# A change to a kernel

A Trainium2 kernel in Tile. Each change is traced through the code before it is run; then its result is given, and at the end why.

## The inputs

From the reference program:

~~~python
D_MODEL = 1024
BATCH = 1
SEQ = 1024
DEPTH = 2
N_A = DEPTH // 2
N_B = DEPTH - N_A
HEAD_DIM = 64
MIX_WIDTH = D_MODEL
MEM_HEADS = 4
MEM_WIDTH = MEM_HEADS * HEAD_DIM
MEM_LEN = 256
CONV_CH = MIX_WIDTH - MEM_WIDTH
CONV_K = 3
NSA_HEADS = CONV_CH // HEAD_DIM
NSA_KV_GROUPS = 2
NSA_HPG = NSA_HEADS // NSA_KV_GROUPS
N_BRANCH = 3
NSA_Q_WIDTH = NSA_HEADS * HEAD_DIM
NSA_GATE_WIDTH = NSA_HEADS * N_BRANCH
CMP_LEN = 32
CMP_STRIDE = 16
CMP_HIDDEN = 256
SEL_BLOCK = 64
SEL_TOPK = 16
N_LOCAL_SEL = 2
WINDOW = 512
Q_BLOCK = 128
REL_BUCKETS = 32
REL_MAX_DIST = 1024
FF_DIM = 4 * D_MODEL
EPS = 1e-6
NEG = -1e30
FORCE_SCORE = 1e4
kernel_name = "yoco_shortconv_nsa_hybrid"
_drawn_inputs = setup_inputs
def setup_inputs(seed: int = 0) -> dict:
    key = jax.random.key(seed)
    ks = jax.random.split(key, 22)
    def nrm(k, shape, scale):
        return jax.random.normal(k, shape, jnp.float32) * scale
    def gain(k, shape):
        return 1.0 + 0.1 * jax.random.normal(k, shape, jnp.float32)
    a_in = 3 * CONV_CH + MEM_WIDTH
    b_in = NSA_Q_WIDTH + NSA_GATE_WIDTH + MEM_WIDTH
    return {
        "x": nrm(ks[0], (BATCH, SEQ, D_MODEL), 1.0),
        "mem": nrm(ks[1], (BATCH, MEM_LEN, D_MODEL), 1.0),
        "mix_norm": gain(ks[2], (DEPTH, D_MODEL)),
        "a_w_in": nrm(ks[3], (N_A, D_MODEL, a_in), D_MODEL ** -0.5),
        "a_conv_w": nrm(ks[4], (N_A, CONV_K, CONV_CH), CONV_K ** -0.5),
        "b_w_in": nrm(ks[5], (N_B, D_MODEL, b_in), D_MODEL ** -0.5),
        "b_q_gain": gain(ks[6], (N_B, HEAD_DIM)),
        "kv_norm": gain(ks[7], (D_MODEL,)),
        "w_kv_shared": nrm(ks[8], (D_MODEL, 6 * NSA_KV_GROUPS * HEAD_DIM), D_MODEL ** -0.5),
        "k_gain": gain(ks[9], (N_BRANCH, HEAD_DIM)),
        "cmp_pos": nrm(ks[10], (2, CMP_LEN, HEAD_DIM), 0.1),
        "cmp_w1": nrm(ks[11], (2, CMP_LEN * HEAD_DIM, CMP_HIDDEN), (CMP_LEN * HEAD_DIM) ** -0.5),
        "cmp_w2": nrm(ks[12], (2, CMP_HIDDEN, HEAD_DIM), CMP_HIDDEN ** -0.5),
        "rel_bias": nrm(ks[13], (REL_BUCKETS, NSA_HEADS), 0.5),
        "mem_norm": gain(ks[14], (D_MODEL,)),
        "mem_w_kv": nrm(ks[15], (DEPTH, D_MODEL, 2 * MEM_WIDTH), D_MODEL ** -0.5),
        "mem_q_gain": gain(ks[16], (DEPTH, HEAD_DIM)),
        "mem_k_gain": gain(ks[17], (DEPTH, HEAD_DIM)),
        "w_out": nrm(ks[18], (DEPTH, MIX_WIDTH, D_MODEL), MIX_WIDTH ** -0.5),
        "mlp_norm": gain(ks[19], (DEPTH, D_MODEL)),
        "w_up": nrm(ks[20], (DEPTH, D_MODEL, FF_DIM), D_MODEL ** -0.5),
        "w_down": nrm(ks[21], (DEPTH, FF_DIM, D_MODEL), FF_DIM ** -0.5),
    }
def setup_inputs(seed=0):
    import zlib
    import numpy as np
    out = dict(_drawn_inputs(seed))
    spreads = {}
    factors = {'b_q_gain': 8.0,
     'kv_norm': 3.485,
     'k_gain': 8.0,
     'cmp_pos': 3.876,
     'mem_norm': 7.456,
     'mem_q_gain': 8.0,
     'mem_k_gain': 8.0}
    for name, (base, spread) in spreads.items():
        noise = np.random.default_rng([zlib.crc32(name.encode()), seed]).standard_normal(out[name].shape)
        drawn = base * np.exp(spread * noise) if base else spread * noise
        out[name] = __import__('jax').numpy.asarray(drawn.astype(out[name].dtype))
    for name, factor in factors.items():
        out[name] = (out[name] * factor).astype(out[name].dtype)
    return out
~~~

## The kernel

This version passes the check below. Parts that the changes do not touch are left out, as marked.

~~~python
import heapq
import math
from contextlib import ExitStack
import concourse.bass as bass
import concourse.tile as tile
from concourse import mybir
from concourse._compat import with_exitstack
F32 = mybir.dt.float32
F32R = mybir.dt.float32r
AF = mybir.ActivationFunctionType
OP = mybir.AluOpType
AX = mybir.AxisListType
S, D = 1024, 1024
ORDER = 'uUKccccMddddqQ', 'uUKccccMddddQq'
P2 = [0, 0, 1, 0, 5, 1, 2, 2, 2, 1, 1, 2, 0, 1]
# ... lines 16 to 21 stand in the diff
SS, SW, PT, MMB, LG, TR, WB, TM, RR, MS = 4, 4, 2, 3, 2, 2, 3, 5, 5, 3
CH = 512
KT = D // 128
HD = 64
EPS = 1e-6
BIG = 2.0 ** 100
N_STRIP, N_WSTRIP, N_CSTRIP = 1024, 128, 120
XA = N_STRIP + 127
XB = N_WSTRIP + 127
NY = 127
XC = 16 * NY
WP = XA + XB
# ... lines 34 to 43 left out
class Issue:
    HOP = 0.2
    def __init__(self):
        self.now = 0.0
        self.held = {e: [] for e in "AVP"}
        self.threads = []
    def pe(self, cost):
        self.now += cost
    def chain(self, *ops, at=None):
        t = self.now if at is None else max(at, self.now)
        t += self.HOP
        for engine, cost in ops:
            held = self.held[engine]
            while held and held[0][1] < self.now:
                held.pop(0)
            i = 0
            while i < len(held) and held[i][0] < t + cost:
                t = max(t, held[i][1])
                i += 1
            t += cost
            held.insert(i, (t - cost, t))
            t += self.HOP
        return t
# ... lines 67 to 70 left out
    def run(self, main):
        last = [main, 0.0, False]
# ... lines 73 to 99 left out
def mmc(n):
    return (n if n >= 256 else 4 * n) / 2400
def vc(n):
    return 0.07 + n / 960
def ac(n):
    return 0.2 + n / 1200
@with_exitstack
def trunk(ctx: ExitStack, tc: tile.TileContext, a, out):
    nc = tc.nc
    consts = ctx.enter_context(tc.tile_pool(name="consts", bufs=1))
    lo = ctx.enter_context(tc.tile_pool(name="lo", bufs=1))
    sb = ctx.enter_context(tc.tile_pool(name="sb", bufs=1))
    psum = ctx.enter_context(tc.tile_pool(name="psum", bufs=1, space=bass.MemoryType.PSUM))
    dram = ctx.enter_context(tc.tile_pool(name="dram", bufs=1, space=bass.MemoryType.DRAM))
    def home(tag):
        return lo if tag in ("ks", "kw", "qs", "ptH", "ptL") else sb
    V, ACT, POOL, PE, DMA, LD = nc.vector, nc.scalar, nc.gpsimd, nc.tensor, nc.sync, nc.gpsimd
# ... lines 117 to 125 left out
    ACT.activation(half, half, AF.Copy, scale=ones)
# ... lines 127 to 138 left out
    def scratch(name, shape, dt=F32):
        return dram.tile(shape, dt, name=name)
# ... lines 141 to 151 left out
    mkd = [[scratch(f"mkd{l}_{t}", [128, 2, 256]) for t in range(2)] for l in range(2)]
# ... lines 153 to 156 left out
    iss = Issue()
    chain, spawn = iss.chain, iss.spawn
    def tmp(name="tmp"):
        return sb.tile([128, CH], F32, name=name, tag="tmp", bufs=TM)
    class Banks:
        def __init__(self, tag, n):
            self.tag, self.n, self.free = tag, n, [0.0] * n
        def get(self):
            yield lambda: bool(self.free)
            yield heapq.heappop(self.free)
            return psum.tile([128, 512], F32, name=self.tag, tag=self.tag, bufs=self.n)
        def put(self, t):
            heapq.heappush(self.free, t)
    class Room:
        def __init__(self, tag, n, shape):
            self.tag, self.n, self.shape = tag, n, shape
        def get(self, shape=None, dt=F32, keep=0):
            yield lambda: self.left > keep
            self.left -= 1
            return self.tile(shape, dt)
        def tile(self, shape=None, dt=F32):
            return sb.tile(shape or self.shape, dt, name=self.tag, tag=self.tag, bufs=self.n)
        def put(self, k=1):
            self.left += k
    def room(tag, n, shape):
        r = Room(tag, n, shape)
        r.left = n
        return r
    raws = room("raw", 2, [128, 2, CH])
    sss, sws = room("ss", SS, [128, 1088]), room("sw", SW, [128, 640])
    evs = room("ev", 2, [128, 256])
    mm, lgb, trb, pvb = Banks("mm", MMB), Banks("lg", LG), Banks("tr", TR), Banks("pv", 1)
    class Flag:
        def __init__(self, t=None):
            self.t = t
        def wait(self):
            yield lambda: self.t is not None
            yield self.t
    def split(src, H, L):
        ACT.activation(H, src, AF.Copy)
        V.tensor_tensor(L, src, f(H), op=OP.subtract)
    def three(ps, wH, wL, xH, xL, start, stop):
        PE.matmul(ps, wH, xH, start=start, stop=False)
# ... lines 200 to 220 stand in the diff
            split_done[n] = (H, L, chain(("A", ac(w)), ("V", vc(w)), at=t))
# ... lines 222 to 229 stand in the diff
    class Tiles(list):
        pass
    def dense(n, hs, evac, is_late=False, nk=KT, ntok=CH):
        ps = yield from mm.get()
        for k in range(nk):
            if k % 4 == 0:
                H, L = yield from w_get(n + k // 4)
            yield lambda: len(hs) > k and hs[k] is not None
            yield hs[k][2]
            three(ps[:, :ntok], H[:, k % 4], L[:, k % 4], hs[k][0], hs[k][1], k == 0, k == nk - 1)
            iss.pe(3 * mmc(ntok))
        r = evac(ps)
        if is_late:
            late(r)
        else:
            mm.put(r if isinstance(r, float) else (yield from r))
    def token_r(sq, rhs, nv, scale, at, npart=128, ntok=CH):
        nt = ntok // 128
        yield at
        ps = yield from trb.get()
# ... lines 250 to 253 left out
        ms = sb.tile([128, 8], F32, name="ms", tag="ms", bufs=MS)
        V.tensor_scalar(ms[:, :nt * nv], ps[:, :nt * nv], scale, EPS, op0=OP.mult, op1=OP.add)
        r = sb.tile([128, 8], F32, name="r", tag="rr", bufs=RR)
        POOL.tensor_tensor(r[:, :nt * nv], ms[:, :nt * nv], half[:, :nt * nv], op=OP.pow)
        t = chain(("V", 0.1))
        trb.put(t)
        return r, chain(("P", 0.4 + 0.17 * nt * nv), at=t)
    def bcast_r(r, at, ntok=CH):
        nt = ntok // 128
        yield at
        ps = yield from trb.get()
# ... lines 265 to 268 left out
    R, Hs = {}, {}
    def x_norm(key, xs, ntok=CH):
        acc = (yield from raws.get())[:, 0]
        for k in range(KT):
            x, t = yield from xs(k)
            yield t
            if k == 0:
                ACT.activation(acc[:, :ntok], x, AF.Square)
                t = chain(("A", ac(ntok)))
            else:
                q = tmp("sq")
# ... lines 280 to 284 left out
    def row_r(key, acc, t, ntok=CH):
        r, t = yield from token_r(acc, ones, 1, 1.0 / D, t, ntok=ntok)
        raws.put()
        ps = yield from bcast_r(r, t, ntok)
        rs = sb.tile([128, CH], F32, name="rs", tag="rs", bufs=2)
# ... lines 290 to 292 left out
        R[key] = (rs, t)
    def p_tile(k):
        return (lo.tile([128, CH], F32R, name="pH", tag="pH", bufs=8),
                lo.tile([128, CH], F32R, name="pL", tag="pL", bufs=8))
    def q_tile(k=0):
        return (lo.tile([128, CH], F32R, name="qH", tag="qH", bufs=8),
                lo.tile([128, CH], F32R, name="qL", tag="qL", bufs=8))
    def s_tiles():
        res = []
        for tag, w, bufs in (("ks", 4, 1), ("kw", 4, 1), ("vs", 2, 1), ("vw", 2, 1), ("T", 2, 2), ("T", 2, 2)):
# ... lines 303 to 313 left out
    def late_norm(key, xs, g0, tiles):
# ... lines 315 to 318 left out
        for k in range(KT):
            x, t = yield from xs(k)
            yield t
            H, L = tiles(k)
# ... lines 323 to 332 left out
    def x_scale(key, xs, rkey, g0, tiles, ntok=CH, pace=0.6):
        hs = Hs[key]
        yield lambda: rkey in R
        rs, t = R.pop(rkey) if rkey[0] != "b" else R[rkey]
        yield t
        for k in range(KT):
            x, t = yield from xs(k)
            yield t
            h = tmp("h")
            V.scalar_tensor_tensor(h[:, :ntok], x, prm[:, g0 + k:g0 + k + 1], rs[:, :ntok],
                                   op0=OP.mult, op1=OP.mult)
            H, L = tiles(k)
            split(h[:, :ntok], H[:, :ntok], L[:, :ntok])
            t = chain(("V", vc(ntok)), ("A", ac(ntok)), ("V", vc(ntok)))
            hs.append((H[:, :ntok], L[:, :ntok], t))
            yield iss.now + pace
        getattr(xs, "close", int)()
    RQ = {}
    def halves(ps, gcol, n):
        H, L = (sb.tile([128, CH], F32R, name=x, tag="tmp", bufs=TM)[:, :n] for x in ("hnH", "hnL"))
        ACT.activation(H, ps, AF.Copy, scale=gcol)
        V.scalar_tensor_tensor(L, ps, gcol, f(H), op0=OP.mult, op1=OP.subtract)
        return H, L
    def gain_only(ps, gcol, dst, key, done, rkey):
        rq = yield from raws.get()
        raw, q = rq[:, 0], rq[:, 1]
        t = iss.now
        if rkey is not None:
            yield lambda: rkey in R
            V.tensor_tensor(raw, ps, R[rkey][0], op=OP.mult)
            ps, t = raw, chain(("V", vc(CH)), at=R[rkey][1])
        ACT.activation(q, ps, AF.Square)
        o = halves(ps, gcol, CH)
        for i in range(2):
            DMA.dma_start(dst[:, i], f(o[i]))
        t0 = chain(("A", ac(CH)), at=t)
        t = chain(("A", ac(CH)), ("V", vc(CH)), at=t)
        def rest():
            r, t1 = yield from token_r(q, ind2, 2, 1.0 / HD, t0)
            raws.put()
            rqt = sb.tile([128, 16], F32, name="rq", tag="rq", bufs=4)
            POOL.tensor_copy(rqt[:, :8], r)
            POOL.tensor_scalar(rqt[:, 8:], r, -1.0, None, op0=OP.mult)
            RQ[key] = rqt
            done.t = max(chain(("P", 0.4), at=t1), t + 2.5)
        spawn(rest())
        return t
    def v_rows(ps, dst):
        vt = sb.tile([128, 4, 128], F32R, name="vt", tag="tmp", bufs=TM)
        src = ps.rearrange("p (h d) -> p h d", d=64)
        ACT.activation(vt[:, :, :64], src, AF.Copy)
        V.tensor_tensor(vt[:, :, 64:], src, f(vt)[:, :, :64], op=OP.subtract)
        DMA.dma_start(dst, f(vt))
        return chain(("A", ac(256)), ("V", vc(256)))
    def bias_setup():
        tab = consts.tile([33, 12], F32, name="tab")
        DMA.dma_start(tab, a["table"])
        tabs = consts.tile([33, 2, 12], F32R, name="tabs")
        split(tab, tabs[:, 0], tabs[:, 1])
        for j in range(NRV // 512):
            oh = lo.tile([33, 512], F32, name="oh", tag="ptH", bufs=PT)
            DMA.dma_start(oh, a["onehot"][:, 512 * j:512 * (j + 1)])
            yield iss.now + 4
            ohr = lo.tile([33, 512], F32R, name="ohr", tag="ptL", bufs=PT)
            ACT.activation(ohr, oh, AF.Copy)
            yield chain(("A", ac(512)))
            ps = yield from lgb.get()
            for i in range(2):
                PE.matmul(ps[:12, :], tabs[:, i], ohr, start=(i == 0), stop=(i == 1))
            iss.pe(0.43)
            rvs = sb.tile([12, 512], F32, name="rvs", tag="tmp", bufs=TM)
            ACT.activation(rvs, ps[:12, :], AF.Copy)
            lgb.put(chain(("A", ac(512))))
            DMA.dma_start(rvd[:, 512 * j:512 * (j + 1)], rvs)
        yield iss.now + 5
        for h in range(12):
            dst = skd[h][0:128 * (WP + 1)].rearrange("(p w) -> p w", w=WP + 1)[:, :WP]
            DMA.dma_start(dst, rvd[h:h + 1, :WP].to_broadcast([128, WP]))
            yield iss.now + 12
        for i in range(8):
            src = rvd[:, WP:WP + XC].rearrange("h (b y) -> b h y", y=NY)
            DMA.dma_start(tcd[16 * i:16 * (i + 1)], src[:, :, 7 - i:7 - i + N_CSTRIP])
            yield iss.now + 12
        z = tmp("z")[:, :128]
        POOL.memset(z, 0.0)
        for c in (31, 63):
            for hl in range(2):
                DMA.dma_start(kcd[:, hl, :, c], z[:64, :2])
            DMA.dma_start(vcd[:, c, :], z[:2, :])
    def mem_norm():
        xs = lo.tile([128, KT, 256], F32, name="memx", tag="ks", bufs=1)
        DMA.dma_start(xs, a["memT"])
        t0 = iss.now + 8
        def src(k):
            yield t0
            return xs[:, k], 0.0
        hH = lo.tile([128, KT, 256], F32R, name="memH", tag="kw", bufs=1)
        hL = [sb.tile([128, 4, 256], F32R, name="memL", tag="T", bufs=2) for _ in range(2)]
        yield from x_norm(("mem",), src, 256)
        yield from x_scale("mem", src, ("mem",), C_MEMG, lambda k: (hH[:, k], hL[k // 4][:, k % 4]), 256)
    FOUR = (mm, mm, lgb, lgb)
    def wide(hs, cols, evac, n, banks):
        kp = 512 // cols
        ps = []
        for b in banks:
            ps.append((yield from b.get())[:, :cols])
        for k in range(KT):
            if k % kp == 0:
                H, L = yield from w_get(n + k // kp, cols)
            yield lambda: len(hs) > k
            yield hs[k][2]
            for j in range(len(ps)):
                xH, xL = (x[:, 128 * j:128 * j + 128] for x in hs[k][:2])
                three(ps[j], xH, xL, H[:, k % kp], L[:, k % kp], k == 0, k == KT - 1)
                iss.pe(3 * mmc(cols))
                yield 0
        spawn(evac(ps, banks))
    def wide_units(m, key, cols, evac, w, banks=FOUR):
        kp = 512 // cols
        hs, ps = Hs[key], []
        def piece(k0, n):
            if k0 == 0:
                for b in banks:
                    ps.append((yield from b.get())[:, :cols])
            H, L = yield from w_get(n, cols)
            for k in range(k0, k0 + kp):
                yield lambda: len(hs) > k
                yield hs[k][2]
                for j in range(len(ps)):
                    xH, xL = (x[:, 128 * j:128 * j + 128] for x in hs[k][:2])
# ... lines 463 to 469 left out
    def heads(ps, banks, nh, gains, dsts, dones, more=None, rkey=None):
# ... lines 471 to 473 left out
        for _ in range(-(-len(ps) // per)):
# ... lines 475 to 480 left out
        rs, rt, ts = [], [], []
# ... lines 482 to 504 left out
        else:
            for i in range(nh // 2):
                rqt = sb.tile([128, 16], F32, name="rq", tag="rq", bufs=4)
                for j in range(0, len(ps), nb):
                    src = rt[j // nb].rearrange("p (j h) -> p j h", h=nh)[:, :, 2 * i:2 * i + 2]
                    for s, v in enumerate((1.0, -1.0)):
                        POOL.tensor_scalar(rqt[:, 8 * s + 2 * j:8 * s + 2 * (j + nb)].rearrange("p (j h) -> p j h", h=2),
                                           src, v, None, op0=OP.mult)
                RQ[rkey + (i,)] = rqt
        yield t
        for i in range(nh // 2):
# ... lines 516 to 520 left out
            t1 = chain(("A", ac(nt)), ("V", vc(nt)))
# ... lines 522 to 527 left out
    def memkv_units(l, flags):
# ... lines 529 to 531 left out
        def evac(ps, banks):
            def more(j):
                t = v_rows(ps[j][:, 256:], mvd[l][128 * j:128 * j + 128])
                dones[2].t = t + 2.5
                return t
            yield from heads(ps, banks, 4, [nmkg[:, l:l + 1]] * 2, mkd[l], dones, more)
        wide_units(m, "mem", 512, evac, a["mkv_w"][l], (mm, lgb))
        return m
    def finish(pv, parts, dst, done):
        ev = yield from evs.get()
        ACT.activation(ev, pv[:, :256], AF.Copy)
        t0 = chain(("A", ac(256)))
        pvb.put(t0)
        mv = sb.tile([128, 256], F32, name="mv", tag="mv", bufs=2)
        w = parts[0][0][1] - parts[0][0][0]
        for (c0, c1), hf in parts:
            lo, ot = 64 * hf, 64 * (1 - hf)
            DMA.dma_start(mv[lo:lo + 64, :w], ev[ot:ot + 64, c0:c1])
        def rest():
            yield t0 + 2.5
            for (c0, c1), hf in parts:
                lo = 64 * hf
# ... lines 554 to 562 left out
    def pt_split(ps, np_, n):
        H = lo.tile([128, 512], F32R, name="ptH", tag="ptH", bufs=PT)
        L = lo.tile([128, 512], F32R, name="ptL", tag="ptL", bufs=PT)
# ... lines 566 to 570 left out
        q = lo.tile([128, 2, CH], F32R, name="qs", tag="qs", bufs=2)
# ... lines 572 to 575 left out
        k = lo.tile([128, 2, 1088], F32R, name="ks", tag="ks", bufs=1)
# ... lines 577 to 580 left out
        v = sb.tile([128, 9, 128], F32R, name="vs", tag="vs", bufs=1)
# ... lines 582 to 585 left out
    def mem_attn(l, c, waits, dones):
# ... lines 587 to 589 left out
        qs = [load_q(mqd[l][c][t]) for t in range(2)]
# ... lines 591 to 595 left out
    def mem_unit(l, c, t, hf, jp, q, kH, kL, v, dones):
# ... lines 597 to 613 left out
        t1 = chain(("V", 0.7), ("A", 1.2))
# ... lines 615 to 619 left out
        before = stage2[0]
# ... lines 621 to 650 left out
        k = lo.tile([128, 2, 1088], F32R, name="ks", tag="ks", bufs=1)
        w = lo.tile([128, 2, 1024], F32R, name="kw", tag="kw", bufs=1)
# ... lines 653 to 658 left out
    def load_v(c, g):
        nck, nt = 32 * (c + 1), CH * (c + 1)
        vs = sb.tile([128, 9, 128], F32R, name="vs", tag="vs", bufs=1)
        vw = sb.tile([128, 8, 128], F32R, name="vw", tag="vw", bufs=1)
# ... lines 663 to 666 left out
    def load_t(c, t):
        q = load_q(qd[c][t])
        ts = []
        for hf in range(2):
            h = 2 * t + hf
            s = sb.tile([128, 1272], F32, name="T", tag="T", bufs=2)
            lo = 512 if c == 0 else 0
# ... lines 674 to 680 left out
    def nsa_first(c, t, il, q, ts, ks, hf, st):
        kH, kL, wH, wL = ks
        i = 4 * c + il
        nck, nk = 32 * (c + 1), 128 * (i + 1)
        w0 = max(0, i - 4)
# ... lines 686 to 690 left out
        T = ts[hf]
# ... lines 692 to 708 left out
        for p0, p1 in pieces(max(nck + nk, 256)):
# ... lines 710 to 716 left out
            t1 = biased(s, lg, d0, d1, p0, T[:, m + d0:m + d1], 1, n)
# ... lines 718 to 721 left out
        for p0, p1 in pieces(max(nw, 256)):
# ... lines 723 to 729 left out
            t1 = biased(w, lg, d0, d1, p0, T[:, m + d0:m + d1], 2, n)
# ... lines 731 to 733 left out
    def nsa_second(c, t, il, ss, sw, st, at, vget, before, done):
        i = 4 * c + il
        nck, nk = 32 * (c + 1), 128 * (i + 1)
        w0 = max(0, i - 4)
# ... lines 738 to 748 left out
        for x, x0, x1, br in ((ss, nck, nck + nk, 1), (sw, 0, nw, 2), (ss, 0, nck, 0)):
# ... lines 750 to 759 left out
        vs, vw, tv = vget()
# ... lines 761 to 766 left out
        for gi, ks in enumerate(groups + [None]):
# ... lines 768 to 782 left out
            if old is not None:
                H, L, t1, ks = old
# ... lines 785 to 796 left out
    def nsa(c, waits, dones):
# ... lines 798 to 800 left out
        for t in range(6):
            g = t // 3
            if t % 3 == 0:
                ks = load_k(c, g)
                vbox = {}
                t1 = iss.now + 8
# ... lines 807 to 812 left out
            for il in range(4):
                st = sb.tile([128, 32], F32, name="st3", tag="st3", bufs=4)
                ss, sw, at = [], [], 0.0
                for hf in range(2):
# ... lines 817 to 819 left out
                    at = max(at, t3)
# ... lines 821 to 823 left out
    X, Qs = {}, {}
# ... lines 825 to 833 left out
    def again(src):
        box = {}
# ... lines 836 to 853 left out
    def reload(src):
        box = {}
# ... lines 856 to 882 left out
    def u_end(c, t, ps):
# ... lines 884 to 887 left out
        free = chain(("V", 0.9))
# ... lines 889 to 899 left out
    def a_u(c, t, n):
        def evac(ps):
            conv_sb["v"] = yield from sws.get()
            t1 = u_end(c, t, ps)
            sws.put()
            return t1
        yield from dense(n, Hs["a", c], evac)
    def a_gate_b(c, t, n):
        def evac(ps):
            yield lambda: ("y", c, t) in conv_sb
            y = conv_sb["y", c, t]
            V.tensor_tensor(y, ps, y, op=OP.mult)
            free = chain(("V", vc(CH)))
            H, L = q_tile()
            split(y, H, L)
            Qs[c][t] = (H, L, chain(("A", ac(CH)), ("V", vc(CH)), at=free))
            sss.put()
            return free
# ... lines 918 to 921 left out
    def first_units(*ns):
        ps = []
        for bank in (mm, mm, mm, lgb):
            ps.append((yield from bank.get()))
        hs = Hs["a", 0]
        for k in range(KT):
            H, L = yield from w_get(ns[k])
# ... lines 929 to 937 left out
        def rest():
            yield lambda: "r2" in conv_sb
            mm.put((yield from gate_c_end(0, ps[2])))
            conv_sb["v"] = yield from sws.get()
            lgb.put(u_end(0, 0, ps[3]))
            sws.put()
        spawn(rest())
    def y_load(l, c, ts, waits):
        for w in waits:
            yield from w.wait()
        for t in ts:
            H, L = q_tile() if l == 0 else p_tile(t)
            LD.dma_start(H, yd[l][c][t][:, 0, :])
            LD.dma_start(L, yd[l][c][t][:, 1, :])
            Qs[c][t] = (H, L, iss.now + 5)
    def out_unit(c, t, load, n):
        def evac(ps):
            yield lambda: len(X[c]) > t
            x = X[c][t][0]
            V.tensor_tensor(x, ps, x, op=OP.add)
            X[c][t][1] = chain(("V", vc(CH)))
            X[c][t][2] += 1
            return X[c][t][1]
        if t == 0:
            spawn(load())
        yield from dense(n, Qs[c], evac)
    As = [None] * KT
    def up_unit(c, l, j, n):
        def evac(ps):
            if l == 0:
                yield lambda: ("m", c) in R
            r = tmp("relu")
            ACT.activation(r, ps, AF.Relu)
            free = chain(("A", ac(CH)))
            if l == 0:
                rs, t = R["m", c]
                V.tensor_tensor(r, r, rs, op=OP.mult)
                ACT.activation(r, r, AF.Square)
                t = chain(("V", vc(CH)), ("A", ac(CH)), at=max(free, t))
            else:
                V.tensor_tensor(r, r, r, op=OP.mult)
                t = chain(("V", vc(CH)), at=free)
            H, L = q_tile()
            split(r, H, L)
            As[j] = (H, L, chain(("A", ac(CH)), ("V", vc(CH)), at=t))
            yield 0
            return free
# ... lines 985 to 990 stand in the diff
            V.tensor_tensor(x, ps, x, op=OP.add)
            X[c][t][1] = chain(("V", vc(CH)))
            X[c][t][2] += 1
            if last is not None:
                DMA.dma_start(last(t), x)
            return X[c][t][1]
        yield from dense(n, As, evac)
    def u_unit(kvi, c, done, n):
        def evac(ps):
            t = tmp("u")
            ACT.activation(t, ps, AF.Copy)
            DMA.dma_start(ud[kvi][:, CH * c:CH * c + CH], t)
            done.t = chain(("A", ac(CH)))
            return done.t
        yield from dense(n, Hs["kv", c], evac)
    def kv_unit(c, dones, n):
        def evac(ps, banks):
            done = dones[2]
            def more(j):
                t = v_rows(ps[j][:, 256:], vd[CH * c + 128 * j:CH * c + 128 * j + 128])
                done.t = t + 2.5
                return t
            yield from heads(ps, banks, 4, [nkg[:, b:b + 1] for b in range(2)],
                             [kd[b][:, :, CH * c:CH * c + CH] for b in range(2)], dones, more)
        yield from wide(Hs["kv", c], 512, evac, n, FOUR)
    def q_unit(c, i, dones, n):
        yield from wide(Hs["b", c], 384, lambda ps, banks: heads(
            ps, banks, 6, [qg] * 3, [qd[c][3 * i + t] for t in range(3)], dones), n, FOUR)
    def memgate_unit(c, dones, n):
        def evac(ps, banks):
            g = consts.tile([128, 4, 36], F32, name=f"gate{c}")
            gf = g.rearrange("p a b -> p (a b)")
            def more(j):
                ACT.activation(g[:, j], ps[j][:, 256:], AF.Exp, scale=-1.0)
                t = chain(("A", ac(36)))
                if j == 3:
                    V.tensor_scalar(gf, gf, 1.0, None, op0=OP.add)
                    V.reciprocal(gf, gf)
                    gates[c] = g
                    dones[2].t = chain(("V", 1.2), at=t)
                return t
            yield from heads(ps, banks, 4, [mqg[:, 1:2]] * 2, [mqd[1][c][t] for t in range(2)], dones,
                             more, (1, c))
        yield from wide(Hs["b", c], 292, evac, n, FOUR)
    FS = {}
    def cmp_start(kvi, c, w):
# ... lines 1037 to 1041 left out
        t0 = 0 if c == 0 else 496
# ... lines 1043 to 1048 left out
        F = yield from sss.get([128, 16, 2, nb])
# ... lines 1050 to 1057 left out
        for i in range(2):
            src = F[:, 8 * i:8 * i + 8].rearrange("p k g c -> p k (g c)")
# ... lines 1060 to 1065 left out
    def cmp_unit(kvi, c, j, flag, n):
# ... lines 1067 to 1072 left out
        ps = hid[kvi, c]
        for k in range(4):
            kk = 4 * j + k
            if k % 2 == 0:
                H, L = yield from w_get(n + k // 2, 256)
# ... lines 1078 to 1085 left out
    def cmp_end(kvi, c, ps, flag):
# ... lines 1087 to 1093 left out
        t1 = chain(("A", ac(256)))
# ... lines 1095 to 1101 left out
        def half_tile(name, tag, bufs):
            return home(tag).tile([128, 2, 64], F32, name=name, tag=tag, bufs=bufs)[:, :, :nr]
# ... lines 1104 to 1107 left out
        V.tensor_tensor(t, y, y, op=OP.mult)
        V.tensor_scalar(t, t, 0.044715, 1.0, op0=OP.mult, op1=OP.add)
        V.tensor_tensor(t, t, y, op=OP.mult)
        ACT.activation(t, t, AF.Tanh, scale=math.sqrt(2.0 / math.pi))
        V.tensor_scalar(t, t, 0.5, 0.5, op0=OP.mult, op1=OP.add)
        hT = half_tile("hT", "mv", 2)
        V.tensor_tensor(hT, t, y, op=OP.mult)
# ... lines 1115 to 1117 left out
        if kvi == 0:
# ... lines 1119 to 1123 left out
            t1 = chain(("A", 0.3))
# ... lines 1125 to 1133 left out
            t1 = chain(("V", 0.1))
# ... lines 1135 to 1143 left out
            o = sb.tile([64, 2, 64], F32R, name="kco", tag="tmp", bufs=TM)
            split(kn[:, :nr], o[:, 0, :nr], o[:, 1, :nr])
            for i in range(2):
                DMA.dma_start(kcd[:, i, :, b0:b0 + nb], f(o)[:, i, :nr].rearrange("p (g c) -> p g c", g=2))
        else:
# ... lines 1149 to 1151 left out
            o = sb.tile([64, 128], F32R, name="vco", tag="tmp", bufs=TM)
            split(po[:nr, :64], o[:nr, :64], o[:nr, 64:])
            lgb.put(chain(("A", 0.3), ("V", 0.2)))
            for g in range(2):
                DMA.dma_start(vcd[g, b0:b0 + nb, :], f(o)[nb * g:nb * g + nb, :])
        flag.t = iss.now + 4
    plan = []
    def unit(lst, fn, *args, w=()):
        lst.append((fn, args, w))
    def start(lst, fn, *args):
        def go():
            gen = fn(*args)
            spawn(gen)
            yield 0
        lst.append((go, (), ()))
# ... lines 1167 to 1176 left out
    def conv_units(m, c, t):
        w = a["a_w"]
        unit(m, a_gate_c, c, t, w=[w[2 + 3 * t]])
        unit(m, a_u, c, t, w=[w[3 + 3 * t]])
        unit(m, a_gate_b, c, t, w=[w[4 + 3 * t]])
    def out_units(c, l, load):
        m = []
        for t in range(KT):
            unit(m, out_unit, c, t, load, w=[a["wo"][l, t]])
        return m
    def x_here():
        yield 0
    def x_load(c, src, ready):
        def load():
            yield ready
            X[c] += [x_tile(src(k)) for k in range(KT)]
# ... lines 1193 to 1201 stand in the diff
        if l == 0:
            yield from late_norm(("m", c), resident(c, 1), C_MLPG, p_tile)
            return
        del Hs["m", c][:]
        R.pop(("m", c), None)
        yield from x_norm(("m", c), resident(c, 1))
        yield from x_scale(("m", c), resident(c, 1), ("m", c), C_MLPG + 8, p_tile)
# ... lines 1209 to 1219 stand in the diff
    normed = set()
    def b_norm(c):
        yield from x_norm(("b", c), resident(c, 5))
        normed.add(c)
    def kv_scale(c):
        yield from x_scale(("kv", c), reload(lambda k: xsd[c][k]), ("b", c), C_KVG, s_tiles())
    def kvb_units(c, flags):
        m = []
        w = a["kv_w"]
        us = [Flag(), Flag()]
        def flag():
# ... lines 1231 to 1234 left out
        for ch in ORDER[c]:
            g = []
            if ch in "uU":
                i = "uU".index(ch)
                unit(g, u_unit, i, c, us[i], w=[w[i]])
                start(g, cmp_start, i, c, us[i])
            elif ch == "K":
                unit(g, kv_unit, c, [flag(), flag(), flag()], w=[(a["kvt_w"], 512)])
            elif ch in "cd":
                i = "cd".index(ch)
                unit(g, cmp_unit, i, c, js[i], fl[i], w=[a["cw1"][i, js[i]]])
                js[i] += 1
            elif ch == "M":
                unit(g, memgate_unit, c, [flag(), flag(), flag()], w=[(a["bm_w"], 292)])
            else:
                i = "Qq".index(ch)
                unit(g, q_unit, c, i, [flag(), flag(), flag()], w=[(a["bq_w"][i], 384)])
# ... lines 1252 to 1258 left out
    def weave(m, groups, gaps):
        res = []
        for n, g in zip(gaps, groups):
            res += m[:n] + g
            del m[:n]
# ... lines 1264 to 1273 left out
    X[0] = []
    def begin():
        for k in range(4):
            X[0].append(x_tile(a["xT"][0, k]))
            if k < WB:
                w_dma(k)
        DMA.dma_start(ident, a["ident"])
        DMA.dma_start(fold, a["fold"])
        DMA.dma_start(ind2, a["ind2"])
    p_free = set()
    def a_norm(c, xs):
        if c == 0:
            yield from late_norm(("a", 0), xs, C_MIXG, p_tile)
            r2 = sb.tile([128, CH], F32, name="r2", tag="vw", bufs=1)
            V.tensor_tensor(r2, R["a", 0][0], R["a", 0][0], op=OP.mult)
            chain(("V", vc(CH)))
# ... lines 1290 to 1295 left out
    def warm():
        z = sb.tile([128, 2, CH], F32, name="zero", tag="T", bufs=2)[:, 0]
        V.memset(z, 0.0)
        ps = yield from trb.get()
        for i in range(NWARM):
            PE.matmul(ps, z[:, :128], z, start=i == 0, stop=i == NWARM - 1)
        trb.put(iss.now)
# ... lines 1303 to 1306 left out
    unit(plan, first_units, w=[a["a_w"][:4, :, 128 * k:128 * k + 128].rearrange("t p c -> p t c") for k in range(KT)])
    unit(plan, a_gate_b, 0, 0, w=[a["a_w"][4]])
# ... lines 1309 to 1314 left out
    for t in range(4, 6):
        conv_units(m, 0, t)
    kv = memkv_units(1, fmk[1])
    plan += mixed(m, kv) + kv[len(m):]
    def after(n, box):
        yield lambda: len(box) >= n
        for x in list(box):
            yield from x.wait()
    def ya(c):
        yield from after(8, fy[c])
        yield from y_load(0, c, [6, 7], [])
    def fresh(lst, c):
        do(lst, lambda: X.__setitem__(c, []))
    start(plan, ya, 0)
    start(plan, m_norm, 0, 0)
    plan += out_units(0, 0, x_here)
# ... lines 1331 to 1342 stand in the diff
    def kv0():
        yield from ya(1)
        yield from kv_scale(0)
    start(plan, kv0)
    for t in range(6):
        conv_units(plan, 1, t)
    fresh(plan, 1)
    start(plan, m_norm, 1, 0)
    m = out_units(1, 0, x_load(1, lambda k: a["xT"][1, k], lambda: 0 in normed))
    s = kvb_units(0, fkv[0])
    m += mlp_units(1, 0)
    plan += weave(m, s, P2)
    start(plan, attention, 0, fkv[0] + fmk[1], fat[0])
    plan += m[:-8]
    def yb(c):
        Qs[c] = [None] * KT
        yield from after(32, fat[c])
        yield from y_load(1, c, list(range(KT)), [])
# ... lines 1361 to 1372 left out
    plan += m[:-8]
    start(plan, yb, 1)
    m = m[-8:]
    plan += m[:NTAIL]
    fresh(plan, 1)
    start(plan, m_norm, 1, 1)
    plan += out_units(1, 1, x_apart)
    plan += m[NTAIL:]
    plan += mlp_units(1, 1)
    items = []
    for fn, args, w in plan:
        ns = []
# ... lines 1385 to 1391 stand in the diff
            yield from fn(*args)
    iss.run(main())
_DEV = ["xT", "memT", "a_w", "am_w", "bq_w", "bm_w", "kv_w", "kvt_w", "mkv_w", "wo", "wu", "wd", "cw1", "cw2",
        "prm", "table", "onehot", "ident", "fold", "ind2"]
def _layout(i):
    import numpy as np
    g = {k: np.asarray(v) for k, v in i.items()}
    def tiles(w):
        k, n = w.shape
        return w.reshape(k // 128, 128, n // 128, 128).transpose(2, 1, 0, 3).reshape(n // 128, 128, -1)
    def rows(w):
        k, n = w.shape
        return w.reshape(-1, 4, 128, n).transpose(0, 2, 1, 3).reshape(-1, 128, 4 * n)
    d = {}
    d["xT"] = g["x"][0].reshape(2, CH, KT, 128).transpose(0, 2, 3, 1)
    d["memT"] = g["mem"][0].reshape(256, KT, 128).transpose(2, 1, 0)
# ... lines 1408 to 1412 left out
    def cols(w):
        return w.reshape(KT, 128, -1).transpose(1, 0, 2).reshape(128, -1)
# ... lines 1415 to 1423 left out
    d["wu"] = np.stack([tiles(g["w_up"][l]) for l in range(2)])
    d["wd"] = np.stack([np.stack([tiles(g["w_down"][l][1024 * b:1024 * b + 1024]) for b in range(4)])
                        for l in range(2)])
    d["cw1"] = np.stack([rows(g["cmp_w1"][j]) for j in range(2)])
    d["cw2"] = g["cmp_w2"].reshape(2, 2, 128, 64).transpose(0, 2, 1, 3)
    p = np.zeros((128, NPRM), np.float32)
    for l in range(2):
        p[:, C_MIXG + 8 * l:C_MIXG + 8 * l + 8] = g["mix_norm"][l].reshape(KT, 128).T
        p[:, C_MLPG + 8 * l:C_MLPG + 8 * l + 8] = g["mlp_norm"][l].reshape(KT, 128).T
        p[:, C_MQG + l] = np.tile(g["mem_q_gain"][l], 2)
        p[:, C_MKG + l] = np.tile(g["mem_k_gain"][l], 2)
    p[:, C_KVG:C_KVG + 8] = g["kv_norm"].reshape(KT, 128).T
    p[:, C_MEMG:C_MEMG + 8] = g["mem_norm"].reshape(KT, 128).T
# ... lines 1437 to 1485 left out
~~~

## The check

Each version is built for the chip and then run in the instruction-level simulator with its race detector on. The run must end, and the outputs must be finite and agree with the reference within bounds. A version can fail by a data race, a semaphore race, a deadlock, NaN or inf, wrong values, a read of memory that it has not written, or a refusal by the build. The simulator fills memory that was never written with NaN and refuses most reads of bytes that still belong to an earlier tile. Tile gives a tile its slot at its first write; tiles of one tag take their slots in the order in which the code first writes them, while other ready work may be reordered; a deadlock over slots is found when the kernel is built. The race detector takes semaphore waits and drains, with what follows from them, as order. Queue order serves between TensorE's matmuls and transposes, except in the row-tile case below; on another engine it does not order a compute instruction's write after an earlier compute instruction's read, whatever the distance. It also counts as data races, when nothing orders them, two engines on one PSUM bank and 32-partition quadrant, reads included; two matmuls from different row tiles of one tiling mode into one bank and quadrant; and two Pool instructions in which different Q7 cores both read or both write the same 16 partitions, the cores being counted from each operand's start partition. A wait on an engine's compute instruction covers its earlier compute instructions. Most reads of SBUF or PSUM bytes last written under another tensor's name are refused, padding included.

## Change 1, to the kernel above

~~~diff
--- before.py
+++ after.py
@@ -16,6 +16,7 @@
 P3 = [8, 0, 0, 0, 0, 1, 1, 0, 1, 0, 1, 1, 0, 4]
 NTAIL = 6
 NWARM = 2
+COMBINED = (0, 0), (1, 1)
 AHEAD = 1
 PACE = 2.5
 LGM = 0.3
@@ -200,21 +201,57 @@
         PE.matmul(ps, wH, xL, start=False, stop=False)
         PE.matmul(ps, wL, xH, start=False, stop=stop)
     units, dma_done, split_done = [], {}, {}
+    class Combo:
+        def __init__(self, box, loads=(), out=None, op=None):
+            self.box, self.loads, self.out, self.op = box, loads, out, op
+    def combos(w0, w1):
+        box = {}
+        return [Combo(box, [("11", w0[:, :512])], "11"),
+                Combo(box, [("21", w1[:, :512]), ("22", w1[:, 512:])], "S1", ("21", "22", OP.add)),
+                Combo(box, [("12", w0[:, 512:])], "12"),
+                Combo(box, (), "S2", ("S1", "11", OP.subtract)),
+                Combo(box, (), "S4", ("12", "S2", OP.subtract)),
+                Combo(box, (), "S3", ("11", "21", OP.subtract)),
+                Combo(box, (), "22")]
     def w_dma(n):
         if n < len(units) and n not in dma_done:
+            u = units[n]
+            if isinstance(u, Combo):
+                for name, src in u.loads:
+                    if name[0] == "1":
+                        t = sb.tile([128, 512], F32, name="wraw", tag="wraw", bufs=WB)
+                    else:
+                        t = sb.tile([128, 512], F32, name="wr2", tag="sw", bufs=SW)
+                    DMA.dma_start(t, src)
+                    u.box[name] = (t, iss.now + 3.5)
+                dma_done[n] = None
+                return
             t = sb.tile([128, 512], F32, name="wraw", tag="wraw", bufs=WB)
-            if len(units[n].shape) == 3:
-                DMA.dma_start(t.rearrange("p (t c) -> p t c", c=128), units[n])
+            if len(u.shape) == 3:
+                DMA.dma_start(t.rearrange("p (t c) -> p t c", c=128), u)
             else:
-                t = t[:, :units[n].shape[1]]
-                DMA.dma_start(t, units[n])
+                t = t[:, :u.shape[1]]
+                DMA.dma_start(t, u)
             dma_done[n] = (t, iss.now + 3.5)
+    combined = set()
+    def w_combine(n):
+        if n < len(units) and isinstance(units[n], Combo) and units[n].op and n not in combined:
+            combined.add(n)
+            u = units[n]
+            w_dma(n)
+            x, y, op = u.op
+            (xt, t0), (yt, t1) = u.box[x], u.box[y]
+            o = sb.tile([128, 512], F32, name="wS", tag="T", bufs=2)
+            POOL.tensor_tensor(o, xt, yt, op=op)
+            u.box[u.out] = (o, chain(("P", 1.45), at=max(t0, t1)))
     def w_split(n):
         if n < len(units) and n not in split_done:
             w_dma(n)
+            w_combine(n)
             H = lo.tile([128, 512], F32R, name="wH", tag="wH", bufs=WB)
             L = lo.tile([128, 512], F32R, name="wL", tag="wL", bufs=WB)
-            raw, t = dma_done[n]
+            u = units[n]
+            raw, t = u.box[u.out] if isinstance(u, Combo) else dma_done[n]
             w = raw.shape[1]
             H, L = H[:, :w], L[:, :w]
             split(raw, H, L)
@@ -222,8 +259,13 @@
     def w_get(n, cols=128):
         for i in range(n, n + WB):
             w_split(i)
+        w_combine(n + WB)
         w_dma(n + WB)
         w_dma(n + WB + 1)
+        for i, far in ((n + WB + 2, 3), (n + WB + 3, 2)):
+            if i < len(units) and isinstance(units[i], Combo) and (far == 3 or not units[i].loads
+                                                                    or units[i].loads[0][0][0] == "2"):
+                w_dma(i)
         H, L, t = split_done[n]
         yield t
         return [x.rearrange("p (k c) -> p k c", c=cols) for x in (H, L)]
@@ -985,6 +1027,136 @@
         if j == 0:
             As[:] = [None] * KT
         yield from dense(n, Hs["m", c], evac, True)
+    HT = CH // 2
+    hold, Ts, t_room = {}, [None] * 4, {}
+    def up_combined(c, l, j, n):
+        k = j % 4
+        def evac(ps):
+            if l == 0:
+                yield lambda: ("m", c) in R
+            if j < 4:
+                yield lambda: not hold
+                r = hold[k] = sb.tile([128, CH], F32, name="ra", tag="vw", bufs=1)
+            else:
+                yield lambda: k in hold
+                r = tmp("relu")
+            ACT.activation(r, ps, AF.Relu)
+            free = chain(("A", ac(CH)))
+            if l == 0:
+                rs, t = R["m", c]
+                V.tensor_tensor(r, r, rs, op=OP.mult)
+                ACT.activation(r, r, AF.Square)
+                t = chain(("V", vc(CH)), ("A", ac(CH)), at=max(free, t))
+            else:
+                V.tensor_tensor(r, r, r, op=OP.mult)
+                t = chain(("V", vc(CH)), at=free)
+            if j < 4:
+                V.tensor_tensor(r[:, HT:], r[:, HT:], r[:, :HT], op=OP.subtract)
+                t = chain(("V", vc(HT)), at=t)
+            H, L = q_tile()
+            split(r, H, L)
+            As[j] = (H, L, chain(("A", ac(CH)), ("V", vc(CH)), at=t))
+            if j >= 4:
+                ra = hold[k]
+                V.tensor_tensor(ra[:, HT:], r[:, HT:], ra[:, HT:], op=OP.subtract)
+                V.tensor_tensor(ra[:, :HT], ra[:, HT:], ra[:, :HT], op=OP.subtract)
+                V.tensor_tensor(r[:, :HT], ra[:, HT:], r[:, :HT], op=OP.subtract)
+                t23 = t_room[c, l][k // 2]
+                t4 = t_room[c, l][2 + k // 2][:, k % 2]
+                H, L = t23[:, 2 * (k % 2)], t23[:, 2 * (k % 2) + 1]
+                split(ra, H, L)
+                split(r[:, :HT], t4[:, :HT], t4[:, HT:])
+                del hold[k]
+                Ts[k] = (H, L, t4, chain(("V", 3 * vc(HT)), ("A", ac(CH)), ("V", vc(CH)), ("A", ac(HT)),
+                                         ("V", vc(HT)), at=t))
+            yield 0
+            return free
+        if j == 0:
+            As[:] = [None] * KT
+            Ts[:] = [None] * 4
+            if (c, l) not in t_room:
+                t_room[c, l] = [lo.tile([128, 4, CH], F32R, name="t23", tag=x, bufs=1) for x in ("ks", "kw")]
+                t_room[c, l] += [lo.tile([128, 2, CH], F32R, name="t4", tag="qs", bufs=2) for _ in range(2)]
+        yield from dense(n, Hs["m", c], evac, True)
+    sums = {}
+    def sums_get(c, l, t):
+        if t < 4:
+            tag = "ptL" if t else "ptH"
+            r = [lo.tile([128, 2, HT], F32, name="sums", tag=tag, bufs=PT) for _ in range(2)]
+            return [r[0][:, 0], r[0][:, 1], r[1][:, 0], r[1][:, 1]]
+        if l == 0 and t == 6:
+            return [sb.tile([128, HT], F32, name="sums", tag=x, bufs=2) for x in ("ev", "ev", "mv", "mv")]
+        if l == 0:
+            r = sb.tile([128, 4, HT], F32, name="sums", tag="vs", bufs=1)
+        else:
+            r = (yield from raws.get()).rearrange("p a b -> p (a b)").rearrange("p (a b) -> p a b", b=HT)
+        return [r[:, i] for i in range(4)]
+    def down_pair(c, l, t, b, last, *ns):
+        A, B = slice(0, HT), slice(HT, CH)
+        yield lambda: len(X[c]) > t + 1
+        x0, x1 = X[c][t][0], X[c][t + 1][0]
+        if b == 0:
+            sums[t] = yield from sums_get(c, l, t)
+        s1, s5, s6, s7 = sums[t]
+        def operand(i, k):
+            if i < 2:
+                H, L, at = As[k]
+            elif i in (2, 4):
+                H, L, at = As[k + 4]
+            else:
+                H, L, t4, at = Ts[k]
+                if i == 6:
+                    return t4[:, A], t4[:, B], at
+            h = (A, B, A, B, B, A)[i]
+            return H[:, h], L[:, h], at
+        def add(to, x, y=None, op=OP.add):
+            V.tensor_tensor(to, to if y is None else y, x, op=op)
+        into = s1, s5, x0[:, A], s6, x0[:, B], s7, x1[:, A]
+        for i in range(7):
+            H, L = yield from w_get(ns[i])
+            bank = yield from mm.get()
+            ps = bank[:, :HT]
+            for k in range(4):
+                yield lambda: (As[k] if i < 2 else As[k + 4] if i in (2, 4) else Ts[k]) is not None
+                xH, xL, at = operand(i, k)
+                yield at
+                three(ps, H[:, k], L[:, k], xH, xL, k == 0, k == 3)
+                iss.pe(3 * mmc(HT))
+            if b == 0 and i in (0, 1, 3, 5):
+                ACT.activation(into[i], ps, AF.Copy)
+                free = chain(("A", ac(HT)))
+            else:
+                add(into[i], ps, op=OP.subtract if i == 6 else OP.add)
+                free = chain(("V", vc(HT)))
+            mm.put(free)
+            n = 0
+            if b == 3:
+                if i == 0:
+                    add(x0[:, A], s1)
+                    n = 1
+                elif i == 1:
+                    add(x0[:, B], s5)
+                    add(x1[:, B], s5)
+                    n = 2
+                elif i == 3:
+                    add(s6, s1)
+                    add(x0[:, B], s6)
+                    n = 2
+                elif i == 5:
+                    add(s7, s6)
+                    add(x1[:, A], s7)
+                    add(x1[:, B], s7)
+                    n = 3
+                    if l and t >= 4:
+                        raws.put()
+            if n:
+                free = chain(("V", n * vc(HT)), at=free)
+            if i in (4, 6):
+                j = t + (i == 6)
+                X[c][j][1] = free
+                X[c][j][2] += 1
+                if last is not None:
+                    DMA.dma_start(last(j), X[c][j][0])
     def down_unit(c, t, last, n):
         def evac(ps):
             x = X[c][t][0]
@@ -1193,9 +1365,12 @@
         return load
     def x_apart():
         yield lambda: Qs[1][KT - 1] is not None
-        for tag in ("ks", "kw"):
-            x = home(tag).tile([128, 4, CH], F32, name="x2", tag=tag, bufs=1)
-            for j in range(4):
+        for i in range(4):
+            if i < 3:
+                x = yield from sss.get([128, 2, CH])
+            else:
+                x = sb.tile([128, 2, CH], F32, name="x2", tag="vs", bufs=1)
+            for j in range(2):
                 DMA.dma_start(x[:, j], xsd[1][len(X[1])])
                 X[1].append([x[:, j], iss.now + 4, 0])
     def m_norm(c, l):
@@ -1209,11 +1384,17 @@
     def mlp_units(c, l):
         m = []
         for b in range(4):
-            for j in range(8):
-                unit(m, up_unit, c, l, j, w=[a["wu"][l, 8 * b + j]])
             last = None
             if b == 3:
                 last = (lambda t: xsd[c][t]) if l == 0 else (lambda t: out[c, t])
+            if (c, l) in COMBINED:
+                for j in (0, 4, 1, 5, 2, 6, 3, 7):
+                    unit(m, up_combined, c, l, j, w=[a["wu"][l, 8 * b + j]])
+                for t in range(0, 8, 2):
+                    unit(m, down_pair, c, l, t, b, last, w=combos(a["wd"][l, b, t], a["wd"][l, b, t + 1]))
+                continue
+            for j in range(8):
+                unit(m, up_unit, c, l, j, w=[a["wu"][l, 8 * b + j]])
             for t in range(8):
                 unit(m, down_unit, c, t, last, w=[a["wd"][l, b, t]])
         return m
@@ -1331,12 +1512,12 @@
     m = mlp_units(0, 0)
     plan += m[:8]
     start(plan, bias_setup)
-    plan += m[8:-16]
+    plan += m[8:-12]
     start(plan, a_norm, 1, again(lambda k: a["xT"][1, k]))
-    plan += m[-16:-8]
+    plan += m[-12:-4]
     do(plan, lambda: p_free.add(1))
     start(plan, b_norm, 0)
-    plan += m[-8:]
+    plan += m[-4:]
     unit(plan, qmem_wide, fmq[1], w=[(a["am_w"], 512)])
     start(plan, mem_attn, 0, 1, fmq[1] + fmk[0], fy[1])
     fkv, fat = {0: [], 1: []}, {0: [], 1: []}
@@ -1385,7 +1566,7 @@
         for x in w:
             ns.append(len(units))
             x, step = x if isinstance(x, tuple) else (x, 512)
-            units += [x] if len(x.shape) == 3 else [x[:, i:i + step] for i in range(0, x.shape[1], step)]
+            units += [x] if isinstance(x, Combo) or len(x.shape) == 3 else [x[:, i:i + step] for i in range(0, x.shape[1], step)]
         items.append((fn, args + tuple(ns)))
     def main():
         for fn, args in items:
~~~

### Trace

1. The hunks, in order.
 - Constants: adds `COMBINED = (0, 0), (1, 1)`.
 - Weight path: `Combo`, `combos`, `w_combine`. Raw tiles go in tags `wraw` (3) and `sw` (4), Pool sums in tag `T` (2). `w_get` gains lookahead.
 - `up_combined`: tags `vw` (1), `tmp` (5), qH/qL (8), `ks`, `kw`, `qs` (2).
 - `sums_get` and `down_pair`: seven products per pair of output tiles. Sums go in `ptH`/`ptL` (2 each), `vs`, `ev`, `mv` or `raw`; banks come from `mm`.
 - `x_apart`: x moves from ks/kw to three `ss` tiles and one `vs`.
 - `mlp_units` and plan slices: 12 units per block instead of 16.
 - Item expansion: accepts `Combo`.

2. Algebra. Weights: A11, A12 are halves of w0; A21, A22 are halves of w1. S1=A21+A22, S2=S1−A11, S4=A12−S2, S3=A11−A21. For j<4, `r[:, HT:]` becomes B12−B11=T1, so As[k] is [B11|T1]. For j>=4, ra's upper half becomes B22−T1=T2, its lower half T2−B11=B22−B12=T3, and r's lower half T2−B21=T4. `h = (A, B, A, B, B, A)[i]` gives A11·B11, S1·T1, A12·B21, S2·T2, S4·B22, S3·T3, and i=6 gives A22·T4. These are Winograd's seven products.

3. Are they recombined correctly? At b=3, x0A gets P1+P2. x0B gets P5, then `add(s6, s1)` and s6, then P3. x1A gets s7=U3 minus P4, and x1B gets P5+U3. All four match. The stores after i=4 (x0) and i=6 (x1) follow the last add to each. `X[c][j][2] += 1` runs once per block, so 1+4=5 still satisfies `resident(c, 5)`. Values close.

4. Weight pipeline. For one pair, "11" and "12" take two `wraw` slots and "21"/"22" two `sw` slots. wS order in `T` is S1, S2, S4, S3. S4 takes S1's slot after the S2 combine and the S1 split, both emitted earlier; S3 takes S2's slot after the S4 combine and the S2 split. "11" is last read by the S3 combine (unit 5), emitted at n=2 by `w_combine(n + WB)`. The next pair's "12" is unit 9, loaded at n=4 by the +5 lookahead. No later load is needed to free an earlier one. Pool operands are all SBUF, none in PSUM. Every box entry is written before use, because combines run in unit order.

5. Plan slices for (0, 0): 4·12=48 units. `m[:8]` is the first eight ups, `m[-12:-4]` the last eight ups, `m[-4:]` the last four pairs. These match the old boundaries. (1, 0) and (0, 1) are not combined, so their `m[:-8]` still holds.

6. Does `hold` stall? Units go 0,4,1,5,2,6,3,7. Evac 0 fills hold[0], evac 4 deletes it, and evac 1 waits `not hold`. One `vw` tile suffices if late evacs progress; the body of `late` is left out. PSUM: `bank[:, :HT]` is one bank, with first k starting and last k stopping. Closed by `k == 0, k == 3`.

7. Sums are held from b=0 to b=3. For t=0, `tag = "ptL" if t else "ptH"` with `bufs=PT` takes two `ptH` tiles, r[0] (s1, s5) and r[1] (s6, s7). PT is 2 (`SS, SW, PT, ... = 4, 4, 2`), so they fill the tag. t=2 fills both `ptL` slots likewise. Last accesses are at b=3 (`add(s6, s1)`, `add(s7, s6)`). Does anyone else use `ptH`/`ptL` within that span?

8. `bias_setup` does: `oh = lo.tile([33, 512], F32, name="oh", tag="ptH", bufs=PT)` and `ohr` in `ptL`. It is started by `start(plan, bias_setup)` right after `plan += m[:8]`, immediately before the first `down_pair` of (0, 0). Trip count: XA=1151, XB=255, WP=1406, XC=2032. The later read `rvd[:, WP:WP + XC]` reaches column 3438, so `NRV // 512` must be at least 7, although the line defining NRV is left out.

9. Interleave. Each `bias_setup` trip contains `yield iss.now + 4` and a chain wait, so roughly 5 per trip and about 35 in all. A product in `down_pair` costs 4·3·256/2400=1.28. Thus s1 is written around 1.3 and s6 around 5 after the start. oh of trip 0 comes first, oh of trip 1 near s6, and oh of trips 2 to 6 come after both sums tiles in code order. `sums_get` at t<4 has no yield that could delay this. Eight ups cost about 41 with only 3 mm banks, so the up evacuations, and with them the wait for R, are already under way.

10. Slot consequence. oh's DMA of a trip from 2 or 3 on needs a `ptH` slot while r[0] and r[1] hold both. It is first written only after a sums tile is released, at b=3. Could it simply wait, since other ready work may pass it? That depends on what is ordered behind it.

11. Behind it: ohr reads oh, the matmul reads ohr, and `ACT.activation(rvs, ps[:12, :], AF.Copy)` reads that bank. rvs is `tag="tmp", bufs=TM`. Tiles of one tag are first written in code order. The relu tiles of blocks 1 to 3 for j>=4, `r = tmp("relu")`, are also `tmp`, and they come after the rvs of trip 2 or 3, which is emitted while block 0's downs are still being issued (about 36 for four pairs).

12. The cycle: oh waits for r[0]/r[1] to be released. That release needs `down_pair` at b=3, hence As[4..7] and Ts of blocks 1 to 3, hence their relu tiles. Those wait for rvs's first write, which needs oh. The Python emission does not stop here, because neither `oh` nor `sums` passes a Room, so nothing at issue time keeps them apart. `ohr` in `ptL` against the t=2 sums adds a second such cycle.

13. Could a different timing avoid it? All seven trips would have to be emitted before s6's first write, or the rvs of the starved trips after the last relu of block 3. The first contradicts the 4-per-trip yields against 1.28 per product; the second contradicts roughly 35 for `bias_setup` against three further blocks, each over 70.

14. Remaining places. `x_apart` puts 1024 floats in `ss` slots of 1088 and `vs` slots of 1152, after `Qs[1][KT - 1] is not None`, which follows attention's 32 flags. In (1, 1), sums at t=4 and t=6 take the two raws and `raws.put()` returns them at b=3. `ks`/`kw` for t23 in (0, 0) follow the memory kv units. `ev`/`mv` at t=6 precede `start(plan, mem_attn, 0, 1, ...)`. Nothing else was found.

15. Weighing: values, operands and weight order hold. The clash of long-lived sums in `ptH` with `bias_setup`'s `oh`, locked through the `tmp` order, is independent of run time and is met when slots are assigned. The forecast is a slot deadlock found by the build. What remains uncertain is the left-out issue loop's exact interleave.

Verdict before the run: it deadlocks (chance of passing: 6 in 100).

### Result

The version deadlocked.

~~~text
DeadlockException: Deadlock detected!
Tile x_7747 (needed by I-7748, InstDMACopy from kernel.py::869) is waiting for a slot of tag 'x' (without tag= or offset=, a tile's tag is its name) of pool 'sb' (bufs=8); all of that tag's slots are held by x_186, x_190, x_194, x_198, x_255, x_282, x_302, x_329.
Tile ss_5628 (needed by I-5629, InstDMACopy from kernel.py::881) is waiting for a slot of tag 'ss' (without tag= or offset=, a tile's tag is its name) of pool 'sb' (bufs=4); all of that tag's slots are held by ss_5196, ss_5199, ss_5243, ss_5252.
Tile ks_6653 (needed by I-6654, InstDMACopy from kernel.py::621) is waiting for a slot of tag 'ks' (without tag= or offset=, a tile's tag is its name) of pool 'lo' (bufs=1); all of that tag's slots are held by t23_2190.
Tile oh_2718 (needed by I-2719, InstDMACopy from kernel.py::436) is waiting for a slot of tag 'ptH' of pool 'lo' (bufs=2); all of that tag's slots are held by sums_2618, sums_2619.
Tile wraw_3035 (needed by I-3036, InstDMACopy from kernel.py::225) is waiting for a slot of tag 'wraw' (without tag= or offset=, a tile's tag is its name) of pool 'sb' (bufs=3); all of that tag's slots are held by wraw_2830, wraw_2872, wraw_2983.
Tile wS_2961 (needed by I-2962, InstTensorTensor from kernel.py::245) is waiting for a slot of tag 'T' of pool 'sb' (bufs=2); all of that tag's slots are held by wS_2894, wS_2941.
Tile mm_2874 (needed by I-2875, InstMatmult from kernel.py::200) is waiting for a slot of tag 'mm' (without tag= or offset=, a tile's tag is its name) of pool 'psum' (bufs=3); all of that tag's slots are held by mm_2780, mm_2802, mm_2854.
Tile wH_2890 (needed by I-2892, InstActivation from kernel.py::197) is waiting for a slot of tag 'wH' (without tag= or offset=, a tile's tag is its name) of pool 'lo' (bufs=3); all of that tag's slots are held by wH_2824, wH_2850, wH_2868.
[cut]
~~~

## Trying a fix

Steps 7 to 12 of the trace found this fault. `oh_2718` waits for `ptH`, held by `sums_2618` and `sums_2619`. The message is cut; its `mm`, `wS`, `wH` and `wraw` waits follow from it. The table staging needs slots that no sum keeps; two `ss` slots from `sss` supply them.

~~~diff
--- before.py
+++ after.py
@@ -433,8 +433,8 @@
         split(tab, tabs[:, 0], tabs[:, 1])
         for j in range(NRV // 512):
-            oh = lo.tile([33, 512], F32, name="oh", tag="ptH", bufs=PT)
+            oh = yield from sss.get([33, 512])
             DMA.dma_start(oh, a["onehot"][:, 512 * j:512 * (j + 1)])
             yield iss.now + 4
-            ohr = lo.tile([33, 512], F32R, name="ohr", tag="ptL", bufs=PT)
+            ohr = yield from sss.get([33, 512], F32R)
             ACT.activation(ohr, oh, AF.Copy)
             yield chain(("A", ac(512)))
@@ -442,4 +442,5 @@
             for i in range(2):
                 PE.matmul(ps[:12, :], tabs[:, i], ohr, start=(i == 0), stop=(i == 1))
+            sss.put(2)
             iss.pe(0.43)
             rvs = sb.tile([12, 512], F32, name="rvs", tag="tmp", bufs=TM)
~~~

With `oh` and `ohr` in `ss`, nothing in `bias_setup` queues behind the sums, so `rvs` and the later relu tiles in `tmp` can be written. Each trip takes two of four rooms and returns both; 512 floats fit in 1088. The combined MLP of (0, 0) uses no `ss`, and the convolutions of the second half come later. The risk is a second fault that the deadlock hid: a clash in (1, 1), a race, or a left-out user of these tags. Chance of passing: 77 in 100.

The patched version passed the check.

The run confirms that moving `oh` and `ohr` to `ss` ends the deadlock, and that the risks named in the forecast did not show; the patched version was not run on a chip. The patch cures the fault and keeps the whole change. It gives up two of the four `sss` rooms during each trip. Another place to mend may be `sums_get`, which could wait until the last trip has been issued. The three edits were tested together.

## Why change 1 failed

A slot frees only when its tile's accessors are done, and the check states that tiles of one tag are first written in code order. A helper that takes slots of a tag therefore must not queue behind tiles whose release depends on its own later tiles, or on tiles that must be first written after those. Before the change, no sums were held in `ptH` or `ptL` from block to block.

On a chip. The build stops while the instructions are being ordered, so no program exists and nothing reaches a chip.

The trace in hindsight. The forecast was right. Steps 7 to 12 decided it.

Step 14 says "Nothing else was found"; the patched version keeps those other placements and passed, so that doubt is settled for the simulator. Step 13's claim that no timing avoids the clash was an estimate from issue costs; the run shows at least one `oh` behind the sums.

Step 8's trip count and step 6's `late` rested on left-out lines. Step 11's `tmp` link is not named in the printed part of the message, and neither is step 12's second link, through `ohr` and the `t == 2` sums in `ptL`, which needs only block 0. Which of the two closed the cycle is therefore not shown; the patch removes both. Step 7 gives `add(s7, s6)` as the last access to its tile; the adds of s7 into x1 come after it, also at `b == 3`, so the conclusion stands.

To carry over. When a change keeps tiles alive across several blocks in a tag that it shares, check every helper started beside it that still takes slots of that tag, and whether its later tiles can be issued before the long-lived ones are released.
